# A change to a kernel

A Trainium2 kernel in raw Bass. Each change is traced through the code before it is run; then its result is given, and at the end why.

## The inputs

From the reference program:

~~~python
D_MODEL = 1024
BATCH = 1
SEQ = 256
DEPTH = 2
N_MEM = 256
HEAD_DIM = 64
MIX_WIDTH = 3 * D_MODEL // 4
MIX_HEADS = MIX_WIDTH // HEAD_DIM
MEM_HEADS = 4
MEM_WIDTH = MEM_HEADS * HEAD_DIM
NSA_KV_GROUPS = 4
NSA_GROUP_SIZE = MIX_HEADS // NSA_KV_GROUPS
KV_WIDTH = NSA_KV_GROUPS * HEAD_DIM
CMP_BLOCK = 32
CMP_STRIDE = 16
CMP_HIDDEN = 2 * HEAD_DIM
SEL_BLOCK = 64
SEL_TOPN = 16
WINDOW = 512
NSA_Q_BLOCK = 64
FORCE_SCORE = 1.0e4
NSA_IN = MIX_WIDTH + 6 * KV_WIDTH + 3 * MIX_HEADS + MEM_WIDTH
DECAY_LORA = 64
ICLR_LORA = 64
GATE_LORA = 160
RW_SHIFT = 3 * MIX_WIDTH + DECAY_LORA + ICLR_LORA + GATE_LORA
RW_IN = RW_SHIFT + MEM_WIDTH
GN_EPS = 64e-5
FFN_HIDDEN = -(-8 * D_MODEL // (3 * 256)) * 256
N_NSA = (DEPTH + 1) // 2
N_RWKV = DEPTH // 2
RMS_EPS = 1e-6
NEG_INF = -1e30
DEPTH_2 = 1
CHUNK = 128
N_SGU_GROUPS = 8
SGU_WIDTH = D_MODEL
SGU_GROUP_DIM = SGU_WIDTH // N_SGU_GROUPS
N_HEADS = 8
HEAD_DIM_2 = 128
ATTN_WIDTH = N_HEADS * HEAD_DIM_2
Q_BLOCK = 128
def setup_inputs(seed=0):
    out = dict(first_inputs(seed))
    for name, value in second_inputs(seed + 1).items():
        if name != "x":
            out[name + "_2"] = value
    return out
def setup_inputs(seed=0):
    import zlib
    import numpy as np
    out = dict(_drawn_inputs(seed))
    spreads = {}
    factors = {'norm_mem': 7.099,
     'rw_w2': 50.981,
     'rw_k_k': 24.576,
     'rw_lnx_b': 14.573,
     'nsa_gate_b': 3.416,
     'rw_a2': 3.084,
     'rw_k_a': 6.412,
     'rw_lnx_w': 7.101}
    for name, (base, spread) in spreads.items():
        noise = np.random.default_rng([zlib.crc32(name.encode()), seed]).standard_normal(out[name].shape)
        drawn = base * np.exp(spread * noise) if base else spread * noise
        out[name] = __import__('jax').numpy.asarray(drawn.astype(out[name].dtype))
    for name, factor in factors.items():
        out[name] = (out[name] * factor).astype(out[name].dtype)
    return out
~~~

## The kernel

This version passes the check below. Parts that the changes do not touch are left out, as marked.

~~~python
import math
from contextlib import ExitStack
import numpy as np
import concourse.bass as bass
from concourse import mybir
F32 = mybir.dt.float32
F32R = mybir.dt.float32r
ALU = mybir.AluOpType
ACT = mybir.ActivationFunctionType
AX = mybir.AxisListType
P = 128
D = 1024
S = 256
QT = S // P
KT = D // P
DH = 64
H = 12
G = 4
R = H // G
# ... lines 20 to 24 left out
CH = 64
NT = H * DH // P
# ... lines 27 to 40 left out
    c = 2 ** int(math.floor(math.log2(n)))
    s = pow2(c)
    if c < n:
        s = s + pow2(2 * c)[0::2][: n - c]
    return [float(np.float32(v)) for v in s]
SLOPES = alibi_slopes(H)
def head_of(p, i):
    gp, r = divmod(i, R)
    return (2 * gp + p) * R + r
def shape_constants():
    i = np.arange(P)[:, None]
    t = np.arange(P)[None, :]
    parts = {}
    parts["ident"] = (i == t)
    row, col = i % CH, np.arange(CH)[None, :]
    parts["wkv_mask"] = np.concatenate([row < col, row <= col], 1)
    for s in (1, 2, 4, 8, 16, 32):
        parts[f"merge{s}"] = (row // (2 * s) == col // (2 * s)) & (row % (2 * s) < s) & (col % (2 * s) >= s)
    parts["chunk_ident"] = row == col
    parts["head_ones"] = (i // DH) == (t // DH)
    heads_of = 2 * np.arange(NT)[None, :, None] + i[:, :, None] // DH
    parts["head_sel"] = (heads_of == np.arange(H)[None, None, :]).reshape(P, -1)
    parts["tri"] = i <= t
    parts["ones"] = np.ones((P, P))
    dist, causal = [], []
    for qt in range(QT):
        k = np.arange((qt + 1) * P)[None, :]
        d = (qt * P + i) - k
        dist.append(np.where(d >= 0, -d, NEG))
        causal.append(np.where(d >= 0, 0.0, NEG))
    parts["dist"] = np.concatenate(dist, 1)
    parts["causal"] = np.concatenate(causal, 1)
    parts["chunk_keep"] = np.broadcast_to((np.arange(S)[None, :] % CH) != 0, (P, S))
    end = np.arange(16)[None, :] * CMP_STRIDE + CMP_BLOCK - 1
    dist, mask = np.zeros((P, QT, 16)), np.zeros((P, QT, 16))
    for qt in range(QT):
        d = qt * P + i - end
        dist[:, qt] = np.where(d >= 0, -d, NEG)
        mask[:, qt] = (d >= 0) & (np.arange(16)[None, :] < NCMP)
    parts["cmp_dist"] = dist.reshape(P, -1)
    parts["cmp_mask"] = mask.reshape(P, -1)
    slopes = np.array([[[SLOPES[head_of(p, j)] for j in range(NT)]] * QT for p in range(2)])
    parts["slopes"] = np.broadcast_to(slopes.reshape(1, -1), (P, 2 * QT * NT))
    parts["q_scale"] = np.concatenate([np.repeat(DH ** -0.5 / slopes[p, 0:1], DH, 0) for p in range(2)], 0)
    parts["dup"] = np.concatenate([i == p * DH + t % DH for p in range(2)], 1)
    parts["head_back"] = (2 * np.arange(NT)[None, :, None] + t[:, None, :] // DH == i[:, :, None]).reshape(P, -1)
    at, cols = {}, 0
    for name, a in parts.items():
        at[name] = (cols, a.shape[1])
        cols += a.shape[1]
    return at, np.ascontiguousarray(np.concatenate([np.asarray(a, np.float32) for a in parts.values()], 1))
VEC = {}
for _n, _k in (("norm1", 16), ("norm_mem", 16), ("norm2", 16), ("mix_pre_g_2", 8), ("ffn_pre_g_2", 8),
               ("rw_w0", 6), ("rw_a0", 6), ("rw_k_k", 6), ("rw_k_a", 6), ("rw_r_k", 6),
               ("rw_lnx_w", 6), ("rw_lnx_b", 6), ("rw_mu", 20)):
    VEC[_n] = (sum(k for _, k in VEC.values()), _k)
MU_LAST = sum(k for _, k in VEC.values())
MU_TAIL = 32
def kernel_program(nc, T, out):
    ctx = ExitStack()
    with ctx:
        build(nc, T, out, ctx)
def build(nc, T, out, ctx):
    def sb(name, n):
        return ctx.enter_context(nc.sbuf_tensor(name, [P, n], F32))
    sems = {}
    def sem(name):
        if name not in sems:
            sems[name] = ctx.enter_context(nc.semaphore(name))
        return sems[name]
    CAT, cst_np = shape_constants()
    base = (nc.sbuf_base + 63) // 64 * 64
    fixed_at = [0]
    def place(name, n, at=None, dtype=F32):
        if at is None:
            column = fixed_at[0]
            fixed_at[0] += (n + 7) // 8 * 8
        else:
            column = SHARED + at
        assert base + 4 * (column + n) <= nc.sbuf_usable_end
# ... lines 121 to 133 stand in the diff
    vec = place("vec", P)
    cmp_w2 = place("cmp_w2", 2 * DH)
    kmem1 = place("kmem1", 2 * S)
    vmem1 = place("vmem1", QT * 256)
    qmem = place("qmem", 2 * S)
    sbuf_s = place("sbuf_s", 2 * 512)
    sbuf_p = place("sbuf_p", 2 * 512)
    sbuf_pt = place("sbuf_pt", 2 * 512)
    zshift = place("zshift", 2 * 2 * (S + 1))
    zdelta = place("zdelta", 2 * S)
    small = place("small", 512)
    row_scale = place("row_scale", S)
    diagonal = place("diagonal", 2 * P).rearrange("p (q t) -> p q t", q=QT)
    fixed_at[0] += (ACT_HI - fixed_at[0]) % LINE
    SHARED = fixed_at[0]
    ARENA = 28672
    arena = place("arena", ARENA, 0)
    W_HI, W_LO = 0, SPLITS * SLOT
    w_hi = place("w_hi", SPLITS * SLOT, W_HI, F32R)
    w_lo = place("w_lo", SPLITS * SLOT, W_LO, F32R)
    FREE = 2 * SPLITS * SLOT
    hT_hi = place("hT_hi", FT * S, FREE, F32R)
    hT_lo = place("hT_lo", FT * S, FREE + FT * S, F32R)
    HT_END = FREE + 2 * FT * S
    x_tm = x_res.rearrange("p (q c) -> p q c", q=QT)
# ... lines 159 to 169 stand in the diff
        return cst[0:rows, o:o + n]
    ident = C("ident")
    def V(name, i):
        if name == "block2":
            return gain2[:, i:i + 1]
        o, _ = VEC[name]
        return vec[:, o + i:o + i + 1]
    arena_at = [0]
    def take(n):
        a = arena[:, arena_at[0]:arena_at[0] + n]
        arena_at[0] += n
        assert arena_at[0] <= ARENA
        return a
    small_at = [0]
    def tiny(n):
        a = small[:, small_at[0]:small_at[0] + n]
        small_at[0] += n
        assert small_at[0] <= 512
        return a
    arena_at[0] = HT_END
    silu = take(2 * S).rearrange("p (b t) -> p b t", b=2)
    hidden = take(2 * S).rearrange("p (b t) -> p b t", b=2)
    L2_START = arena_at[0]
    arena_at[0] = FREE
    qT = take(NT * S).rearrange("p (i t) -> p i t", i=NT)
    kcvT = take(2 * 2 * S).rearrange("p (v g t) -> p v g t", v=2, g=2)
    kselT = take(2 * S).rearrange("p (g t) -> p g t", g=2)
    kwinT = take(2 * S).rearrange("p (g t) -> p g t", g=2)
    vsel = take(QT * 256).rearrange("p (q c) -> p q c", q=QT)
    vwin = take(QT * 256).rearrange("p (q c) -> p q c", q=QT)
    kmem0 = take(2 * S)
    vmem0 = take(QT * 256)
    blocks = take(2 * CMP_BLOCK // 2 * 4 * NCMP).rearrange("p (v l g n) -> p v l g n", v=2, l=CMP_BLOCK // 2, g=4)
    hid = take(2 * 4 * NCMP).rearrange("p (v n) -> p v n", v=2)
    kcb = take(2 * NCMP)
    vcb = take(256)
    s_cmp = take(2 * QT * NT * 16).rearrange("p (h q i n) -> p h q i n", h=2, q=QT, i=NT)
    p_cmpT = take(8 * 384).rearrange("p (u c) -> p u c", u=8)
    posT = take(64)
    pos_rows = take(P)
    vec_rows = take(P)
    gate_b = take(3 * H)
    arena_at[0] = MEM = (arena_at[0] + 7) // 8 * 8
    memory = take(2 * KT * S), take(2 * KT * S)
    cmp_w1 = memory[1].rearrange("p (v l e) -> p v l e", v=2, l=CMP_BLOCK // 2)
    gates = tiny(QT * 3 * H).rearrange("p (q c) -> p q c", q=QT)
    rsum = tiny(2 * 12).rearrange("p (u q) -> p u q", q=QT)
    nmax = tiny(2 * 12).rearrange("p (u q) -> p u q", q=QT)
    coef = tiny(2 * 12).rearrange("p (u q) -> p u q", q=QT)
    PAIRS = [("sel", i) for i in range(NT)] + [("win", i) for i in range(NT)] + [("mem0", i) for i in range(2)]
    pair_sum = tiny(4 * len(PAIRS)).rearrange("p (s h q) -> p s h q", h=2, q=QT)
    pair_max = tiny(4 * len(PAIRS)).rearrange("p (s h q) -> p s h q", h=2, q=QT)
    pair_coef = tiny(4 * len(PAIRS)).rearrange("p (s h q) -> p s h q", h=2, q=QT)
    ssq = tiny(2 * 10).rearrange("p (r q) -> p r q", q=QT)
    rms = tiny(2 * 10).rearrange("p (r q) -> p r q", q=QT)
    c_cmp = tiny(24)
    m_cmp = tiny(24)
    vecs2 = tiny(16)
    gain2 = tiny(8)
    row_total = tiny(2)
    half_sum = tiny(4).rearrange("p (q a) -> p q a", q=QT)
    mem_fm = tuple(tiles(place(f"mem_{part}", KT * S, MEM + m * KT * S, F32R)) for m, part in enumerate(("hi", "lo")))
    def heads_fm():
        return take(NT * S).rearrange("p (i t) -> p i t", i=NT)
    arena_at[0] = 0
    sc = [take(H * 4 * CH).rearrange("p (u b t) -> p u b t", u=H, b=4) for _ in range(2)]
    ems = [take(4 * CH).rearrange("p (u t) -> p u t", u=4) for _ in range(3)]
    cms = [take(4 * CH).rearrange("p (u t) -> p u t", u=4) for _ in range(3)]
    assert arena_at[0] <= FREE
    arena_at[0] = FREE
    ar = take(2 * NT * S).rearrange("p (b i t) -> p b i t", b=2, i=NT)
    kk, r_fm = ar[:, 0], ar[:, 1]
    b_fm = iclr = heads_fm()
    k_fm = kraw = heads_fm()
    v_fm = heads_fm()
    g_fm = heads_fm()
    bonus = heads_fm()
    AFTER = arena_at[0]
    sg, csum, e_in = heads_fm(), heads_fm(), heads_fm()
    lora = take(3 * S).rearrange("p (i t) -> p i t", i=3)
    cross = take(QT * 256).rearrange("p (q c) -> p q c", q=QT)
    knorm = take(S)
    assert arena_at[0] <= ARENA - 4 * H * DH
    e_neg = rows_tm[:, 0:NT * S].rearrange("p (i t) -> p i t", i=NT)
    arena_at[0] = AFTER
    kbv_tm = [take(3 * H * DH).rearrange("p (w c) -> p w c", w=3) for _ in range(2)]
    y0 = [sbuf_s[:, 0:H * DH], take(H * DH)]
    assert arena_at[0] <= AFTER + 3 * NT * S + 3 * S
    tt = place("tt", 2 * H * CH, ACT_LO - SHARED).rearrange("p (r u t) -> p r u t", r=2, u=H)
    tt = [tt[:, pr] for pr in range(2)]
    tms = [zshift[:, gi * 4 * CH:(gi + 1) * 4 * CH].rearrange("p (u t) -> p u t", u=4) for gi in range(3)]
    p_end = tiny(NT * 4).rearrange("p (i c) -> p i c", i=NT)
    y_fm = rows_tm[:, 0:NT * S].rearrange("p (i t) -> p i t", i=NT)
    u_tm = sbuf_p[:, 0:H * DH]
    state = sbuf_pt[:, 0:2 * NT * DH].rearrange("p (b i v) -> p b i v", b=2, i=NT)
    zt = arena[:, AFTER:AFTER + NT * S].rearrange("p (i t) -> p i t", i=NT)
    kk_sq = bonus
    mix_fm = zt
    arena_at[0] = ARENA - 4 * H * DH
    head_back = take(H * DH)
    rw_wa2 = take(H * DH)
    rw_g2 = take(2 * H * DH)
    VEC_DMAS, SMALL_DMAS = len(VEC) + 1, 4
    arena_at[0] = L2_START
    gains = take(4 * D).rearrange("p (g c) -> p g c", g=4)
    GAIN = {"final_norm": 0, "sgu_norm_g_2": 1, "mix_post_g_2": 2, "ffn_post_g_2": 3}
    u_g = take(QT * D).rearrange("p (q c) -> p q c", q=QT)
    v_a = take(QT * D)
    ws_raw = v_a[:, 0:NFH * P].rearrange("p (g t) -> p g t", g=NFH)
    v_a = v_a.rearrange("p (q c) -> p q c", q=QT)
    arena_at[0] = FREE
    q2, k2 = tiles(take(KT * S)), tiles(take(KT * S))
    logf = take(16).rearrange("p (q h) -> p q h", q=QT)
    tmpf = take(48).rearrange("p (a q h) -> p a q h", a=3, q=QT)
    ccum = take(S)
    sel = take(NFH * P).rearrange("p (h t) -> p h t", h=NFH)
    sga = take(QT * D).rearrange("p (q c) -> p q c", q=QT)
    sgb = take(QT * D).rearrange("p (q c) -> p q c", q=QT)
    v_n = take(QT * D).rearrange("p (q c) -> p q c", q=QT)
    assert arena_at[0] <= L2_START
    scaled = zshift[:, 0:1024].rearrange("p (b t) -> p b t", b=2)
    wsT = zshift[:, 0:NFH * P].rearrange("p (g t) -> p g t", g=NFH)
    narrow = zdelta[:, 0:S]
    bn = tiny(24)
    mv = tiny(8)
    b_forget = tiny(8)
    bank = [ctx.enter_context(nc.psum_tensor(f"bank{i}", [P, 512], F32)) for i in range(8)]
    number, uses, slots = {}, {}, []
    turn_of, fills, lower = [0, 0], [0] * 8, [3]
    def unit(name, banks=1, slot=None, upper=False, at=None):
        number[name] = len(number)
        uses[name] = []
        for n in range(banks):
            if at is not None:
                uses[name].append((at + n, fills[at + n]))
                fills[at + n] += 1
                continue
            b = 4 + turn_of[1] % 4 if upper else turn_of[0] % lower[0]
            turn_of[upper] += 1
            uses[name].append((b, fills[b]))
            fills[b] += 1
        if slot:
            slots.append((name, slot))
    def align():
        turn_of[0] += -turn_of[0] % 4
    def cols(w, a, b):
        return w[:, a:b].rearrange("(k p) n -> p k n", p=P)
    def slot_cols(w, a, b):
        return lambda dst: [(dst[:, 0:KT * (b - a)].rearrange("p (k n) -> p k n", k=KT), cols(w, a, b))]
    def slot_rows(w, j):
        return lambda dst: [(dst.rearrange("p (k n) -> p k n", k=2),
                             w[2 * j * P:(2 * j + 2) * P, :].rearrange("(k p) n -> p k n", p=P))]
    def slot_pair(wa, a, wb, b):
        return lambda dst: [
            (dst.rearrange("p (k n) -> p k n", k=KT)[:, :, 0:P], cols(wa, a, a + P)),
            (dst.rearrange("p (k n) -> p k n", k=KT)[:, :, P:2 * P], cols(wb, b, b + P))]
    def slot_q(w, j):
        def loads(dst):
            d = dst.rearrange("p (k n) -> p k n", k=KT)
            for a in range(2):
                for p in range(2):
                    h = head_of(p, 2 * j + a)
                    yield (d[:, :, a * P + p * DH:a * P + (p + 1) * DH], cols(w, h * DH, (h + 1) * DH))
        return loads
    def ffn_units(tag, wa, a0, wb, b0, wo):
        for j in range(FT):
            unit(f"{tag}_in{j}", 1, slot_pair(wa, a0 + j * P, wb, b0 + j * P))
            if j == 0:
                unit(f"scale_{tag}", upper=True)
        for j in range(FT // 2):
            unit(f"{tag}_out{j}", 4 if j == 0 else 0, slot_rows(wo, j), upper=True)
        align()
    nsa = T["nsa_w_in"][0]
    MW = H * DH
# ... lines 344 to 347 left out
    proj |= {"gl": slot_cols(nsa, GL, GL + 3 * H), "qm0": slot_cols(nsa, GL + 3 * H, GL + 3 * H + 256)}
# ... lines 349 to 365 left out
    ffn_units("f0", T["w_ffn_in"][0], 0, T["w_ffn_in"][0], FFN, T["w_ffn_out"][0])
# ... lines 367 to 436 left out
    ffn_units("f1", T["w_ffn_in"][1], 0, T["w_ffn_in"][1], FFN, T["w_ffn_out"][1])
# ... lines 438 to 463 left out
    ffn_units("f2", T["w_gate_2"][0], 0, T["w_up_2"][0], 0, T["w_down_2"][0])
    SCALES = ["f0", "z", "f1", "b", "f2"]
# ... lines 466 to 475 left out
    width |= {"gl": KT * 3 * H, "sf": KT * NFH, "z10": KT * P}
# ... lines 477 to 492 left out
        b, before = uses[name][i]
# ... lines 494 to 502 left out
        b, before = uses[name][i]
# ... lines 504 to 507 left out
    hid_base = {"f0": 0, "f1": FT, "f2": 2 * FT}
# ... lines 509 to 556 left out
    def _(sp):
# ... lines 558 to 561 left out
        for n, (name, loads) in enumerate(slots):
            if n >= RING:
                sp.wait_ge(sem("lo_ready"), PIECES * (n - RING + 1))
            if name == "f0_in4":
                sp.wait_ge(*filled("f0_in0"))
                for dst, src in ((head_back[0:H, :], cst_d[0:H, CONSTANTS:]), (rw_wa2[0:DH, :], T["rw_w2"][0]), (rw_wa2[DH:P, :], T["rw_a2"][0]),
# ... lines 568 to 592 left out
    def _(pool):
# ... lines 594 to 604 left out
        for pr in PR:
            pool.wait_ge(*evacuated(f"sc{pr}_2_1"))
            for li, s in enumerate(MERGES):
                for gi in range(3):
# ... lines 609 to 612 left out
                    pool.tensor_tensor(
                        cms[gi], sc[pr][:, gi * 4:(gi + 1) * 4, 0, :],
                        C(f"merge{s}").unsqueeze(1).to_broadcast((P, 4, CH)), ALU.mult).then_inc(tick(own, "merge_part"), 1)
    @block.tensor
    def _(pe):
# ... lines 618 to 630 left out
        def fm_unit(name, act, half=None):
            if half != 1:
                begin(name)
            n = width[name] // KT
            w = split(name, KT)
            for c in range(0, n, P):
                if half is not None and half != c // P:
                    continue
                for k in range(KT):
                    if c == 0:
                        tile_ready(k)
                        if k % (KT // PIECES) == 0:
                            piece(name, k // (KT // PIECES))
                    ins = product(bank_of(name)[0:min(n, P), c * 2:c * 2 + S], [a[:, k, c:min(c + P, n)] for a in w],
                                  [a[:, k, :] for a in act], k == 0, k == KT - 1)
            if half != 0:
                ins.then_inc(unit_done, 1)
        def tm_unit(name, act, half=None):
            if half != 1:
                begin(name)
            n = width[name] // KT
            w = split(name, KT)
            for qt in range(QT):
                if half is not None and half != qt:
                    continue
                for k in range(KT):
                    if qt == 0:
                        tile_ready(k)
                        if k % (KT // PIECES) == 0:
                            piece(name, k // (KT // PIECES))
                    ins = product(bank_of(name)[:, qt * 256:qt * 256 + n],
                                  [a[:, k, qt * P:(qt + 1) * P] for a in act], [a[:, k, :] for a in w],
                                  k == 0, k == KT - 1)
# ... lines 664 to 731 left out
        def tile_ready(k):
            if expected[0] is not None and k % 2 == 0:
                pe.wait_ge(sem("fm_lo"), expected[0] + k // 2 + 1)
                if k == KT - 2:
                    expected[0] = None
        def all_ready():
            for k in range(0, KT, 2):
# ... lines 739 to 785 left out
        def ffn(tag):
            for j in range(FT):
                fm_unit(f"{tag}_in{j}", fm_of[tag])
# ... lines 789 to 792 left out
        def wkv():
            half = [slice(q * CH, (q + 1) * CH) for q in range(2)]
# ... lines 795 to 803 left out
            def chunk_scores(pr):
                for j in range(3):
                    begin(f"sc{pr}_{j}_0"), begin(f"sc{pr}_{j}_1")
                    for a in range(2):
                        i = 2 * j + a
                        for q in range(2):
                            tok = slice((2 * pr + q) * CH, (2 * pr + q + 1) * CH)
# ... lines 811 to 817 left out
            def first_sums(pr):
# ... lines 819 to 827 left out
                for gi in range(3):
# ... lines 829 to 831 left out
                    for a in range(4):
                        for q in range(2):
                            ins = pe.matmul(bank_of(name)[half[q], a * CH:(a + 1) * CH], tt[pr][half[q], 4 * gi + a, :],
                                            C("chunk_ident")[half[q], :], start=True, stop=True)
                    ins.then_inc(unit_done, 1)
            def merge_left(pr, li):
                s = MERGES[li]
                for gi in range(3):
# ... lines 840 to 846 left out
                    for a in range(4):
                        for q in range(2):
                            ins = pe.matmul(bank_of(name)[half[q], a * CH:(a + 1) * CH], cms[gi][half[q], a, :],
                                            tms[gi][half[q], a, :], start=True, stop=True)
                    ins.then_inc(unit_done, 1)
            def merge_right(pr, li):
                s = MERGES[li]
                for gi in range(3):
# ... lines 855 to 857 left out
                    for turned in range(2 if s < 32 else 1):
                        for a in range(4):
                            for q in range(2):
                                e, t = ems[gi][half[q], a, :], tt[pr][half[q], 4 * gi + a, :]
                                left, right = (t, e) if turned else (e, t)
                                ins = pe.matmul(bank_of(name)[half[q], (4 * turned + a) * CH:(4 * turned + a + 1) * CH],
                                                left, right, start=True, stop=True)
                    ins.then_inc(unit_done, 1)
            def state_sums(c):
# ... lines 867 to 871 left out
                for i in range(NT):
                    for p in range(2):
                        ins = pe.matmul(bank_of(f"z{c}c", p)[half[c % 2], i * DH:(i + 1) * DH],
                                        ar[half[p], 0, i, c * CH:(c + 1) * CH], state[half[p], c % 2, i, :],
                                        start=True, stop=True)
                ins.then_inc(unit_done, 1)
            def chunk_rows(c):
# ... lines 879 to 882 left out
                for p in range(2):
                    begin(f"u{c}c_{p}")
                    pe.wait_ge(*evacuated(f"z{c}c" if c else f"y00_{p}", p if c else 0))
                    for i in range(NT):
                        u = p * NT + i
                        ins = pe.matmul(bank_of(f"u{c}c_{p}")[rq, i * DH:(i + 1) * DH], tt[pr][rq, u, :],
# ... lines 889 to 907 left out
                if c:
                    pe.wait_ge(sem("out_part"), 2 * c)
                    for i in range(NT):
                        for p in range(2):
                            ins = pe.matmul(bank_of(f"o{c}c")[half[p], i * DH:(i + 1) * DH], state[half[p], c % 2, i, :],
                                            ar[half[p], 1, i, c * CH:(c + 1) * CH], start=False, stop=False)
# ... lines 914 to 1057 left out
        def fill(s, half):
            name = FILL[s]
            act = mem_fm if name in MEM_UNITS else fm
            (tm_unit if name in ("vw", "vmem0", "vmem1") else fm_unit)(name, act, half)
        def small_units(s):
            if s == 0:
                turn_narrow("gl", 3 * H)
# ... lines 1065 to 1091 left out
        fm_unit("q0", fm)
        pe.wait_ge(sem("pos_in"), 64)
        pe.transpose(bank[3][:, 0:80], pos_rows[0:80, :], ident[0:80, 0:80]).then_inc(sem("table_full"), 1)
        fm_unit("q1", fm)
        to_fm("tm_ready", 2)
        fm_unit("ks", fm), tm_unit("vs", fm), fm_unit("gl", fm)
# ... lines 1098 to 1100 left out
        for j in range(4):
            row_unit("wo0_", j, 4, fm_of["wo0"])
        residual_to_fm(4, lambda i: evacuated("wo0_0", i))
        ffn("f0")
        residual_to_fm(0, lambda i: evacuated("f0_out0", i))
        def head_sums(name, src, ready, step):
            begin(name)
            for i in range(NT):
                pe.wait_ge(sem(ready), 1 + step * (i // 2))
                ins = pe.matmul(bank_of(name)[0:H, 0:S], C("head_sel")[:, i * H:(i + 1) * H], src[:, i, :],
                                start=(i == 0), stop=(i == NT - 1))
            ins.then_inc(unit_done, 1)
        def head_spread(tag, src):
            for j in range(3):
                begin(f"{tag}_{j}")
                for a in range(2):
                    i = 2 * j + a
                    ins = pe.matmul(bank_of(f"{tag}_{j}")[:, a * S:(a + 1) * S],
                                    head_back[0:H, i * P:(i + 1) * P], src[0:H, :], start=True, stop=True)
# ... lines 1120 to 1146 left out
        def z_with_memory(step):
            fm_unit(("z0", "z1", "z2", "z6", "z7", "z8")[step], fm)
# ... lines 1149 to 1155 left out
        fm_unit("z9", fm)
        spread_scale("z")
        fm_unit("z10", fm)
        fm_unit("qm1", fm)
        fm_unit("z3", fm)
        decay_and_rate()
        fm_unit("z4", fm)
        fm_unit("z5", fm)
# ... lines 1164 to 1183 left out
        for j in range(4):
            if j < 3:
                pe.wait_ge(sem("mix1_lo"), j + 1)
            row_unit("wo1_", j, 4, fm_of["wo1"])
        residual_to_fm(4, lambda i: evacuated("wo1_0", i))
        ffn("f1")
        residual_to_fm(0, lambda i: evacuated("f1_out0", i))
        for j in range(4):
            tm_unit(f"sv{j}", fm)
# ... lines 1193 to 1200 left out
        fm_unit("sf", fm)
        for name in ("fq", "fk"):
            for j in range(4):
                fm_unit(f"{name}{j}", fm)
                if name == "fq" and j == 0:
                    turn_narrow("sf", NFH)
        for j in range(4):
            tm_unit(f"fv{j}", fm)
# ... lines 1209 to 1230 left out
        for m, name in enumerate(FOX_FILL):
# ... lines 1232 to 1234 left out
            tm_unit(name, fm)
# ... lines 1236 to 1241 left out
        tm_unit("gb2", fm), tm_unit("gb3", fm)
        to_fm("tm_ready", 3, 1)
        fm_ready()
        for j in range(4):
            row_unit("wo2_", j, 4, fm_of["wo2"])
        residual_to_fm(4, lambda i: (sem("post_added"), i + 1))
        ffn("f2")
    @block.scalar
    def _(act):
# ... lines 1251 to 1275 left out
        smalls = [
            (cmp_w2[:, 0:DH], T["nsa_cmp_w2"][0, 0]), (cmp_w2[:, DH:2 * DH], T["nsa_cmp_w2"][0, 1]),
            (gate_b, T["nsa_gate_b"].to_broadcast((P, 3 * H))),
# ... lines 1279 to 1281 left out
        assert o == 0
# ... lines 1283 to 1300 left out
        def split_to(end):
            while split_at[0] < end:
# ... lines 1303 to 1309 left out
                if new in MEM_UNITS:
                    w = w_hi[:, (m % SPLITS) * SLOT:(m % SPLITS + 1) * SLOT].rearrange("p (k n) -> p k n", k=KT)
                    raw = ring[:, r * SLOT:(r + 1) * SLOT].rearrange("p (k n) -> p k n", k=KT)
                    for k in range(KT):
                        ins = act.activation(w[:, k, :], raw[:, k, :], copy, scale=V("norm_mem", 8 * int(new[-1]) + k))
                        if k % (KT // PIECES) == KT // PIECES - 1:
                            ins.then_inc(tick(own, "hi_ready"), 1)
                    continue
                for lo, hi in pieces(new):
                    act.activation(w_hi[:, (m % SPLITS) * SLOT + lo:(m % SPLITS) * SLOT + hi],
                                   ring[:, r * SLOT + lo:r * SLOT + hi], copy).then_inc(tick(own, "hi_ready"), 1)
# ... lines 1321 to 1445 left out
        from_banks([(fm, lambda k: ("norm1", k))])
# ... lines 1447 to 1458 left out
        evac("gl", narrow[0:3 * H], src=bank_of("gl")[0:3 * H, 0:S])
# ... lines 1460 to 1467 left out
        from_banks([(fm_of["wo0"], None)])
        rows_ahead("wo0")
        act.wait_ge(*evacuated("wo0_0", 1))
        squares(2, x_tm)
        from_banks([(fm_of["f0"], lambda k: ("norm2", k))])
        ahead("wo0_3")
        root(2)
        ffn("f0", 0)
        act.wait_ge(*evacuated("f0_out0", 1))
        squares(3, x_tm)
        from_banks([(fm, lambda k: ("norm1", 8 + k))], 0)
# ... lines 1479 to 1481 left out
        def z_with_memory(step):
            ahead(("z0", "z1", "z2", "z6", "z7", "z8")[step])
            if step == 0:
                evac("kn", knorm[0:H, :], ACT.Sqrt, src=bank_of("kn")[0:H, 0:S])
# ... lines 1486 to 1512 left out
        act.activation(fm_of["wo1"][0][:, 6:8, :], two("crT"), copy).then_inc(tick(own, "cross_hi"), 1)
        def act_hop(hop, c):
            rq = slice((c % 2) * CH, (c % 2 + 1) * CH)
# ... lines 1516 to 1518 left out
            if hop == "late":
                evac(f"o{c}c", y_fm[:, :, c * CH:(c + 1) * CH], src=bank_of(f"o{c}c")[:, 0:384].rearrange("p (i t) -> p i t", i=NT))
# ... lines 1521 to 1524 left out
        for pr in PR:
            for p in range(2):
                evac(f"y0{pr}_{p}", y0[pr][:, p * 384:(p + 1) * 384], src=bank_of(f"y0{pr}_{p}")[:, 0:384])
            for gi in range(3):
                evac(f"ti{pr}_1_{gi}", flat(tms[gi]), src=bank_of(f"ti{pr}_1_{gi}")[:, 0:4 * CH])
            for s in MERGES:
                for gi in range(3):
                    evac(f"e{pr}_{s}_{gi}", flat(ems[gi]), src=bank_of(f"e{pr}_{s}_{gi}")[:, 0:4 * CH])
# ... lines 1533 to 1545 left out
        act.activation(narrow[0:H, :], narrow[0:H, :], ACT.Sqrt).then_inc(tick(own, "gstd_ready"), 1)
        for j in range(3):
            act.wait_ge(sem("mix1_ready"), j + 1)
            act.activation(fm_of["wo1"][0][:, 2 * j:2 * j + 2, :], mix_fm[:, 2 * j:2 * j + 2, :], copy).then_inc(tick(own, "mix1_hi"), 1)
        rows_ahead("wo1")
        act.wait_ge(*evacuated("wo1_0", 1))
        squares(4, x_tm)
        from_banks([(fm_of["f1"], lambda k: ("norm2", 8 + k))])
        ahead("wo1_3")
        root(4)
        ffn("f1", FT)
# ... lines 1557 to 1559 left out
        from_banks([(fm, lambda k: ("block2", k))], 0)
# ... lines 1561 to 1605 left out
        from_banks([(fm_of["wo2"], None)])
        rows_ahead("wo2")
# ... lines 1608 to 1610 left out
        from_banks([(fm_of["f2"], lambda k: ("ffn_pre_g_2", k))])
        ahead("wo2_3")
        root(8)
        ffn("f2", 2 * FT)
        post_squares(1, "f2_out0", f"f2_out{FT // 2 - 1}")
    @block.vector
    def _(dve):
# ... lines 1618 to 1669 left out
        def from_banks(outs, base=4):
            e = fm_event[0]
            fm_event[0] += 1
            for j in range(4):
                dve.wait_ge(sem("fm_hi"), 4 * e + j + 1)
                for k in (2 * j, 2 * j + 1):
                    for dst, gain in outs:
                        b = bank[base + j][:, (k % 2) * S:(k % 2 + 1) * S]
                        hi = dst[0][:, k, :].bitcast(F32)
                        if gain is None:
                            ins = dve.tensor_tensor(dst[1][:, k, :], b, hi, ALU.subtract)
                        else:
                            ins = dve.scalar_tensor_tensor(out=dst[1][:, k, :], in0=b, scalar=V(*gain(k)), in1=hi,
# ... lines 1683 to 1687 left out
        def split_to(end):
            while split_at[0] < end:
# ... lines 1690 to 1693 left out
                if new in MEM_UNITS:
                    wh, wl = [w[:, (m % SPLITS) * SLOT:(m % SPLITS + 1) * SLOT].rearrange("p (k n) -> p k n", k=KT) for w in (w_hi, w_lo)]
                    raw = ring[:, r * SLOT:(r + 1) * SLOT].rearrange("p (k n) -> p k n", k=KT)
                    for k in range(KT):
                        if k % (KT // PIECES) == 0:
                            dve.wait_ge(sem("hi_ready"), PIECES * m + k // (KT // PIECES) + 1)
                        ins = dve.scalar_tensor_tensor(out=wl[:, k, :], in0=raw[:, k, :], scalar=V("norm_mem", 8 * int(new[-1]) + k),
                                                       in1=wh[:, k, :].bitcast(F32), op0=ALU.mult, op1=ALU.subtract)
                        if k % (KT // PIECES) == KT // PIECES - 1:
                            ins.then_inc(tick(own, "lo_ready"), 1)
                    continue
                for i, (lo, hi) in enumerate(pieces(new)):
                    dve.wait_ge(sem("hi_ready"), PIECES * m + i + 1)
                    c = slice((m % SPLITS) * SLOT + lo, (m % SPLITS) * SLOT + hi)
                    dve.tensor_tensor(w_lo[:, c], ring[:, r * SLOT + lo:r * SLOT + hi], w_hi[:, c].bitcast(F32),
# ... lines 1709 to 1800 left out
        from_banks([(fm, lambda k: ("norm1", k))])
# ... lines 1802 to 1878 left out
        def compressed_probabilities():
# ... lines 1880 to 1890 left out
            gc = gates[:, :, 0:H].rearrange("p q (g h r) -> p h q g r", g=2, h=2)
# ... lines 1892 to 1907 left out
        def step_end(s):
            if s == 0:
# ... lines 1910 to 1912 left out
                dve.tensor_tensor(gates, two("glT")[:, :, 0:3 * H], gate_b.unsqueeze(1).to_broadcast((P, QT, 3 * H)),
# ... lines 1914 to 1938 left out
        dve.tensor_tensor(gain2, vecs2[:, 8:16], vec[:, VEC["mix_pre_g_2"][0]:VEC["mix_pre_g_2"][0] + KT], ALU.mult).then_inc(tick(own, "gain2_ready"), 1)
# ... lines 1940 to 1954 left out
        from_banks([(fm_of["wo0"], None)])
        rows_ahead("wo0")
        residual("wo0_0", "wo0_3")
        from_banks([(fm_of["f0"], lambda k: ("norm2", k))])
# ... lines 1959 to 1962 left out
        ffn("f0", 0)
        residual("f0_out0", f"f0_out{FT // 2 - 1}")
        from_banks([(fm, lambda k: ("norm1", 8 + k))], 0)
# ... lines 1966 to 1998 left out
        def z_with_memory(step):
            mix(("z0", "z1", "z2", "z6", "z7", "z8")[step])
            if step == 0:
# ... lines 2002 to 2008 left out
                dve.tensor_scalar(knorm[0:H, :], knorm[0:H, :], 1e-12, None, ALU.max).then_inc(tick(own), 1)
                dve.wait_ge(*last(own))
                dve.reciprocal(knorm[0:H, :], knorm[0:H, :]).then_inc(tick(own, "knorm_ready"), 1)
# ... lines 2012 to 2029 left out
            if step == 4:
                dve.tensor_tensor(flat(r_fm), flat(r_fm), flat(e_in), ALU.mult).then_inc(tick(own, "wkv_ready"), 1)
                dve.tensor_copy(p_end, e_in.rearrange("p i (c t) -> p i c t", t=CH)[:, :, :, CH - 1]).then_inc(tick(own), 1)
# ... lines 2033 to 2058 left out
        dve.tensor_tensor(fm_of["wo1"][1][:, 6:8, :], two("crT"), fm_of["wo1"][0][:, 6:8, :].bitcast(F32),
                          ALU.subtract).then_inc(freed(own, "crT"), 1)
        wmask = C("wkv_mask").unsqueeze(1).to_broadcast((P, 4, 2 * CH))
        def dve_hop(hop, c):
            rq = slice((c % 2) * CH, (c % 2 + 1) * CH)
# ... lines 2064 to 2081 left out
        for pr in PR:
# ... lines 2083 to 2089 left out
            for gi in range(3):
                us = slice(4 * gi, 4 * gi + 4)
                dve.tensor_tensor(tt[pr][:, us, :], sc[pr][:, us, 0, :],
                                  C("merge1").unsqueeze(1).to_broadcast((P, 4, CH)), ALU.mult).then_inc(tick(own), 1)
                dve.wait_ge(*last(own))
                dve.tensor_tensor(tt[pr][:, us, :], tt[pr][:, us, :],
                                  C("chunk_ident").unsqueeze(1).to_broadcast((P, 4, CH)), ALU.add).then_inc(tick(own, "tt_init"), 1)
        for pr in PR:
            for s in MERGES:
                if pr and ("e", s) in CHAIN_SLOTS:
                    dve_hop(*CHAIN_SLOTS["e", s])
                for gi in range(3):
# ... lines 2102 to 2107 left out
                    dve.tensor_tensor(tt[pr][:, us, :], v4[:, 0], tt[pr][:, us, :], ALU.add).then_inc(freed(own, name), 1)
# ... lines 2109 to 2120 left out
        dve.tensor_scalar(narrow[0:H, :], bank_of("gv")[0:H, 0:S], 1.0 / DH, GN_EPS,
                          ALU.mult, ALU.add).then_inc(freed(own, "gv"), 1)
        dve.wait_ge(sem("gstd_ready"), 1)
        dve.reciprocal(narrow[0:H, :], narrow[0:H, :]).then_inc(tick(own, "rstd_ready"), 1)
# ... lines 2125 to 2136 left out
        for j in range(3):
            dve.wait_ge(sem("mix1_hi"), j + 1)
            ts = slice(2 * j, 2 * j + 2)
            dve.tensor_tensor(fm_of["wo1"][1][:, ts, :], mix_fm[:, ts, :], fm_of["wo1"][0][:, ts, :].bitcast(F32),
                              ALU.subtract).then_inc(tick(own, "mix1_lo"), 1)
        split_to(split_no["wo1_1"] + 1)
        rows_ahead("wo1")
        residual("wo1_0", "wo1_3")
        from_banks([(fm_of["f1"], lambda k: ("norm2", 8 + k))])
# ... lines 2146 to 2149 left out
        ffn("f1", FT)
        residual("f1_out0", f"f1_out{FT // 2 - 1}")
        from_banks([(fm, lambda k: ("block2", k))], 0)
# ... lines 2153 to 2274 left out
        from_banks([(fm_of["wo2"], None)])
        rows_ahead("wo2")
        post_norm(0, "wo2_0", "mix_post_g_2", x_tm, x_tm)
        from_banks([(fm_of["f2"], lambda k: ("ffn_pre_g_2", k))])
# ... lines 2279 to 2282 left out
        ffn("f2", 2 * FT)
# ... lines 2284 to 2290 left out
def kernel(**inputs):
# ... lines 2292 to 2297 left out
    for name in INPUTS:
        a = _np.ascontiguousarray(inputs[name])
        arrays[f"in_{name}"] = a
        tensors[name] = nc.dram_tensor(f"in_{name}", a.shape, _mybir.dt.from_np(a.dtype), kind="ExternalInput").ap()
# ... lines 2302 to 2308 left out
~~~

## The check

Each version is built for the chip and then run in the instruction-level simulator with its race detector on. The run must end, and the outputs must be finite and agree with the reference within bounds. A version can fail by a data race, a semaphore race, a deadlock, NaN or inf, wrong values, a read of memory that it has not written, or a refusal by the build. The simulator fills memory that was never written with NaN and refuses most reads of bytes that still belong to an earlier tile.

## Change 1, to the kernel above

~~~diff
--- before.py
+++ after.py
@@ -121,13 +121,10 @@
         return nc.alloc_sbuf_tensor_at(name, [P, n], dtype, offset=base + 4 * column)[:, :]
     ring = place("ring", RING * SLOT)
     x_res = place("x_res", QT * D)
-    LINE = 128
-    ROOM = LINE // 2
+    LINE, ROOM = 128, 64
     ACT_HI = fixed_at[0]
-    act_hi = place("act_hi", KT * S + ROOM, dtype=F32R)
-    ACT_LO = fixed_at[0]
-    act_lo = place("act_lo", KT * S + ROOM, dtype=F32R)
-    assert (ACT_LO - ACT_HI) % LINE == ROOM
+    act_pair = place("act_pair", 2 * KT * S + ROOM, dtype=F32R)
+    ACT_LO = ACT_HI + KT * S
     rows_tm = place("rows_tm", QT * D)
     CONSTANTS = CAT["head_back"][0]
     cst = place("cst", CONSTANTS)
@@ -159,11 +156,10 @@
     tm = rows_tm.rearrange("p (q c) -> p q c", q=QT)
     def tiles(a):
         return a.rearrange("p (k t) -> p k t", t=S)
-    def home(hi, lo):
-        return (tiles(act_hi[:, hi:hi + KT * S]), tiles(act_lo[:, lo:lo + KT * S]))
-    fm = home(0, ROOM)
-    fm_of = {"wo0": home(0, ROOM), "f0": home(0, ROOM), "wo1": home(16, 16), "f1": home(ROOM, 0),
-             "wo2": home(8, 8), "f2": home(32, 32)}
+    def home(shift):
+        return tuple(tiles(act_pair[:, i * KT * S + shift:(i + 1) * KT * S + shift]) for i in range(2))
+    fm = home(16)
+    fm_of = {"wo0": home(0), "f0": home(8), "wo1": home(48), "f1": home(32), "wo2": home(32), "f2": home(ROOM)}
     hT = (tiles(hT_hi), tiles(hT_lo))
     def C(name, rows=P):
         o, n = CAT[name]
~~~

### Trace

1. The diff, in order.
   - Hunk 1: `act_hi` and `act_lo` (2112 columns each) become one `act_pair` of 2·2048+64 = 4160 columns. `ACT_LO` changes from ACT_HI+2112 to ACT_HI+2048. The assert on the offset modulo 128 goes. `LINE` and `ROOM` keep 128 and 64.
   - Hunk 2: `home(hi, lo)` becomes `home(shift)`. The high part takes columns shift to 2048+shift and the low part takes 2048+shift to 4096+shift. The homes are now fm 16, wo0 0, f0 8, wo1 48, f1 32, wo2 32, f2 64.
   - No semaphore, PSUM bank or instruction changes. `ACT_LO` is also used by a printed line outside the diff: `tt = place("tt", 2 * H * CH, ACT_LO - SHARED)`.

2. Bounds. The largest shift is `ROOM` = 64, so the low part of f2 ends at 4096+64 = 4160, exactly the width of `act_pair`. The next buffer, `rows_tm`, starts at ACT_HI+4160, since 4160 is a multiple of 8. Inside one home, high ends where low begins. No slice leaves the tensor.

3. Space. The two activation buffers of the fixed area took 4224 columns; `act_pair` takes 4160. `fixed_at[0] += (ACT_HI - fixed_at[0]) % LINE` rounds SHARED up to a multiple of 128 columns from ACT_HI. A smaller start cannot round to a larger end, so SHARED does not grow and the assert in `place` still holds.

4. Alignment and operands. Shifts 0, 8, 16, 32, 48 and 64 are whole 4-byte elements. The dtype stays F32R, `tiles` receives 2048 columns and splits them into 8 tiles of 256, and `.bitcast(F32)` is applied as before. Element alignment is what the Trainium skill (SBUF, operand start alignment) requires, so the operands are legal.

5. Does the high part of a new home hit the low part of an old one that is still being read? High of shift s ends at 2048+s and low of shift t starts at 2048+t, so they meet when s > t.
   - wo0 (0) to f0 (8): f0 high tile 7 covers columns 1800 to 2056, and wo0 low tile 0 starts at 2048. The PE issues `row_unit("wo0_", ...)` before `residual_to_fm(4, lambda i: evacuated("wo0_0", i))`, and those transposes feed `from_banks`. The Trainium skill (TensorE) states that matmuls start and complete in program order. The filled bank therefore shows that the old reads are over.
   - f0 (8) to fm (16), wo2 (32) to f2 (64) and f1 (32) to fm (16) have the same shape: the FFN input or row products stand ahead of the transposes in the PE stream.
   - fm (16) to wo2 (32): `to_fm("tm_ready", 3, 1)` follows the last `tm_unit("gb3", fm)`. The early parts of this `to_fm` are left out, but the `from_banks` writes already shared fm's high columns in the passing code.

6. fm (16) to wo1 (48), written piecewise. `act.activation(fm_of["wo1"][0][:, 6:8, :], two("crT"), copy)` writes columns 48+1536 = 1584 to 2096. fm's high tiles 6 and 7 are at 1552 to 2064, and fm's low tile 0 starts at 2064. In the old layout this copy already covered fm's high tiles 6 and 7, and each product unit reads tile 7 after tile 0. The ordering that protected tile 7 also covers low tile 0. The crT waits themselves are left out.

7. Now the alias through `ACT_LO`. `place` with `at` computes `column = SHARED + at`, so `tt` begins at column ACT_LO. Its size is 2·12·64 = 1536.
   - Old layout: `tt` held act_lo columns 0 to 1536. wo1 was `home(16, 16)`: its high part was wholly in act_hi, and its low tiles 6 and 7 started at act_lo column 16+1536 = 1552. Neither met `tt`.
   - New layout, relative to ACT_HI: `tt` is 2048 to 3584. Low tiles 6 and 7 of wo1 are 2048+48+1536 = 3632 to 4144, clear of `tt`. High tile 7 is 48+1792 = 1840 to 2096. Columns 2048 to 2096 lie in both.
   The 48 shared columns are tokens 208 to 255 of high tile 7, and `tt[0][:, 0, 0:48]`.

8. Is that high tile live while `tt` is written? The scalar queue issues the `cross_hi` copy ahead of its pair loop. The vector queue forms the low part from `two("crT")` and the high part, and only afterwards runs, for pr = 0 and gi = 0:
   `dve.tensor_tensor(tt[pr][:, us, :], sc[pr][:, us, 0, :], C("merge1")..., ALU.mult)`.
   With `us` = 0:4 this writes columns 2048 to 2304 on all 128 partitions. Next comes the add of `chunk_ident`, then `dve.tensor_tensor(tt[pr][:, us, :], v4[:, 0], tt[pr][:, us, :], ALU.add)` in the merges. At the end the 48 columns hold entries of the inverse factor of unit 0, with ones on the diagonal.

9. Does anything restore them before wo1 is read? The later high copy is `fm_of["wo1"][0][:, 2 * j:2 * j + 2, :]` for j = 0, 1, 2, that is tiles 0 to 5, columns 48 to 1584. The later low writes cover 2096 to 3632. Neither touches 2048 to 2096, and `cross_hi` is issued once in the printed code. The PE then runs `row_unit("wo1_", j, 4, fm_of["wo1"])` for j = 0 to 3, whose operand includes high tile 7. It multiplies `tt` entries in place of the memory-attention output for 48 tokens and 128 channels.

10. Could the overlap be reported as a race first? The low subtraction reads the high tile on the DVE ahead of the `tt` writes, and its operand comes from the ACT copy. The explicit wait on `cross_hi` falls in left-out lines. The passing version needed it for that same subtraction, so the copy is ordered ahead of the subtraction and of the `tt` write; that the DVE also waits for the subtraction before the `tt` write is likely, in left-out lines. On the far side the PE waits for `mix1_lo`, which the DVE increments after all its `tt` work. The overwrite is ordered.

11. Does `tt` itself suffer? The `cross_hi` copy precedes its initialisation, and the low writes of tiles 0 to 5 come after the merges, over columns that `tt` already shared in the old layout. The wkv result stays right. `tt` against fm: its start now also covers the last 16 columns of fm's high tile 7, but fm's products are already over, since the crT evacuation in step 6 depends on that.

12. Size of the error. The true values are attention outputs over memory; the replacements are a triangular factor whose ones fall at unrelated places. The low part still corrects for the vanished high value. An eighth of the wo1 contraction is wrong for tokens 208 to 255, it enters the residual, and it passes through every later stage. The values stay finite. The tolerance is not printed, which leaves a small doubt.

13. Forecast. Space, bounds, operand rules and the PE ordering between homes all close. The one certain fault on every schedule is `tt` at the moved `ACT_LO` overwriting the tail of wo1's high tile 7 between its write and its read. It is ordered, initialised and finite, so the run should end with wrong values.

Verdict before the run: it gives wrong values (chance of passing: 4 in 100).

### Result

The version read memory that it had not written, or went out of bounds.

~~~text
RuntimeError: Attempt to read data for sbuf tensor act_pair_51 (id: 8) accessed memory that's potentially conflicting with
  - tt_74 (line 121, 
~~~

## Trying a fix

Step 7 found it: the message's `act_pair_51` is the pair holding `wo1`, and `tt_74` owns the 48 shared columns. Line 121, printed after `tt_74`, is the allocation in `place`; the rest is cut. A repair must start `tt` where `wo1`'s high part ends.

~~~diff
--- before.py
+++ after.py
@@ -252,5 +252,5 @@
     y0 = [sbuf_s[:, 0:H * DH], take(H * DH)]
     assert arena_at[0] <= AFTER + 3 * NT * S + 3 * S
-    tt = place("tt", 2 * H * CH, ACT_LO - SHARED).rearrange("p (r u t) -> p r u t", r=2, u=H)
+    tt = place("tt", 2 * H * CH, ACT_LO + 48 - SHARED).rearrange("p (r u t) -> p r u t", r=2, u=H)
     tt = [tt[:, pr] for pr in range(2)]
     tms = [zshift[:, gi * 4 * CH:(gi + 1) * 4 * CH].rearrange("p (u t) -> p u t", u=4) for gi in range(3)]
~~~

Relative to ACT_HI, `tt` now spans 2096 to 3632: exactly `wo1`'s low tiles 0 to 5, rewritten before their read, and clear of tiles 6 and 7 in both parts. No space is added. `tt` newly covers 32 columns of `fm`'s low tile 6, but the `fm` products precede the chunk scores in the PE stream. The remaining risk is another home shift whose waits stand in left-out lines. Chance of passing: 85 in 100.

The patched version passed the check.

The run confirms that moving `tt` by 48 columns removes the refusal; the patched version was not run on a chip. The patch cures the fault, adds no wait and gives up no part of the change. It writes 48 a second time beside `home(48)`, so the two must move together. A repair need not start `tt` at that column, as the try says it must: what the fault asks is that `tt` miss every column of `wo1` that is read with no rewrite in between. "the `fm` products precede the chunk scores in the PE stream" is likely but guessed: the call of `wkv` is left out.

## Why change 1 failed

Two `place` calls over the same bytes make two tensors, and the check refuses most reads of bytes that still belong to the other one, ordered or not. Before the change every column of `wo1` that the scratch buffer covered was rewritten before its read; the tiles not rewritten lay outside it. A chip would be harmed too: by the code, the product would take scratch entries for tokens 208 to 255 (not run).

The trace in hindsight. The cause was found in steps 7 to 9, but the class was wrong. Step 13 says "It is ordered, initialised and finite, so the run should end with wrong values." That assumed that an ordered overwrite by another tensor is readable. Step 10 asked only about a race and never put the check's ownership rule to the overlap, although step 9 had already named the likely read that breaks it: `row_unit("wo1_", j, 4, fm_of["wo1"])`. The refusal stops the run before any comparison, so step 12's error size decides nothing.

Step 5 is also wrong to give f1 (32) to fm (16) the same shape: by its own rule (s > t) the parts do not meet, since fm's high part ends at 2064 and f1's low part starts at 2080. What meets there is the new low part, from 2064, and the old high part, to 2080. Step 5 also never tests a new low part against an old high part, and these meet from fm (16) to wo0 (0) and from wo1 (48) to f1 (32) as well, so step 13 closes the ordering between homes too early; the patched run met no fault there. None of this caused the failure. The deciding numbers of steps 7 and 8 recount correctly.

To carry over. When a change moves a base that another buffer is placed from, or the slices beside that buffer, intersect that buffer with every live slice around it; if two separately placed tensors share bytes, most reads through the old tensor that follow an ordered overwrite, with no rewrite through that tensor in between, are refused by this simulator before values are compared.
